# A change to a kernel

A Trainium2 kernel in raw Bass. Each change is traced through the code before it is run; then its result is given, and at the end why.

## The inputs

From the reference program:

~~~python
D_MODEL = 1024
BATCH = 1
SEQ = 1024
DEPTH = 2
N_MIXERS = 2
HEAD_DIM_A = 64
DIL_GROUPS = ((128, 1), (512, 4), (2048, 16))
HEADS_PER_GROUP_A = 6
N_HEADS_A = HEADS_PER_GROUP_A * len(DIL_GROUPS)
WIDTH_A = N_HEADS_A * HEAD_DIM_A
N_BUCKETS = 32
T5_MAX_DISTANCE = 1024
N_HEADS_B = 16
QK_NOPE_DIM = 64
QK_ROPE_DIM = 32
V_HEAD_DIM = 64
Q_LORA_RANK = 256
KV_LORA_RANK = 128
WIDTH_B = N_HEADS_B * V_HEAD_DIM
IN_B = Q_LORA_RANK + KV_LORA_RANK + QK_ROPE_DIM + WIDTH_B
ROPE_THETA = 10000.0
Q_BLOCK = 128
DEPTH_A = (DEPTH + N_MIXERS - 1) // N_MIXERS
DEPTH_B = DEPTH // N_MIXERS
DEEPNORM_ALPHA = (2.0 * DEPTH) ** 0.25
DEEPNORM_BETA = (8.0 * DEPTH) ** -0.25
LN_EPS = 1e-5
RMS_EPS = 1e-6
NEG_INF = -1e30
DA_HEADS = 4
DA_QK_DIM = 64
DA_V_DIM = 2 * DA_QK_DIM
DA_ROT_DIM = DA_QK_DIM // 4
ROPE_THETA_2 = 500000.0
RET_HEADS = 4
RET_QK_DIM = 32
RET_V_DIM = 2 * RET_QK_DIM
RET_THETA = 10000.0
RET_CHUNK = 128
POOL_GROUPS = 4
POOL_DIM = 64
IN_WIDTH = 2560
D_FF = 2816
def setup_inputs(seed=0):
    out = dict(first_inputs(seed))
    for name, value in second_inputs(seed + 1).items():
        if name != "x":
            out[name + "_2"] = value
    return out
def setup_inputs(seed=0):
    import zlib
    import numpy as np
    out = dict(_drawn_inputs(seed))
    spreads = {}
    factors = {'rel_bias': 8.0, 'ada_b': 8.0, 'b_q_norm': 8.0, 'b_w_uq': 7.866, 'b_kv_norm': 8.0}
    for name, (base, spread) in spreads.items():
        noise = np.random.default_rng([zlib.crc32(name.encode()), seed]).standard_normal(out[name].shape)
        drawn = base * np.exp(spread * noise) if base else spread * noise
        out[name] = __import__('jax').numpy.asarray(drawn.astype(out[name].dtype))
    for name, factor in factors.items():
        out[name] = (out[name] * factor).astype(out[name].dtype)
    return out
~~~

## The kernel

This version passes the check below. Parts that the changes do not touch are left out, as marked.

~~~python
import math
from contextlib import ExitStack
import numpy as np
import concourse.bass as bass
from concourse import mybir
F32 = mybir.dt.float32
F32R = mybir.dt.float32r
BF16 = mybir.dt.bfloat16
ALU = mybir.AluOpType
ACT = mybir.ActivationFunctionType
AXX = mybir.AxisListType.X
ALPHA = 4.0 ** 0.25
NS = 11
MASKED = -8e30
def host_constants():
# ... lines 16 to 40 left out
    by8 = np.arange(1024).reshape(128, 8).T.reshape(1024)
    c["k_rope8"] = np.ascontiguousarray(np.stack([natural(co[by8]), natural(si[by8])], 2))
    tab = np.ones((128, 1024), f)
    tab[64:80], tab[80:96] = co.T, co.T
    tab[96:112], tab[112:128] = -si.T, si.T
# ... lines 46 to 74 left out
        self.program, self.of = None, {}
    def up(self, name, key=None, by=1):
        assert self.of.setdefault(name, self.program) == self.program, (name, self.of[name], self.program)
        self.n[name] = self.n.get(name, 0) + by
        self.value[name, key] = self.n[name]
        return self.sems.get(name), by
    def also(self, name, key):
        self.value[name, key] = self.n[name]
    def at(self, name, key=None):
        return (name, self.value[name, key]) if self.emitting else (name, self.value.get((name, key), 0))
# ... lines 85 to 87 left out
    def then_inc(self, sem, by):
        return self
# ... lines 90 to 92 left out
    def wait_ge(self, name, value):
        if self.passed.get(name, 0) < value:
            self.passed[name] = value
            if self.e is not None:
                self.e.wait_ge(self.sig.sems[name], value)
# ... lines 98 to 101 left out
    def activation(self, *a, **k):
        return self.none if self.e is None else self.e.activation(*a, **k)
    def tensor_copy(self, *a):
        return self.none if self.e is None else self.e.tensor_copy(*a)
    def tensor_tensor(self, *a):
        return self.none if self.e is None else self.e.tensor_tensor(*a)
# ... lines 108 to 124 left out
        return self.none if self.e is None else self.e.memset(*a)
    def dma_start(self, *a):
        return self.none if self.e is None else self.e.dma_start(*a)
class Banks:
# ... lines 129 to 135 stand in the diff
        self.begin()
    def begin(self):
        self.next, self.holds, self.before = {}, {}, {}
    def take(self, key, ring):
        r = self.RINGS[ring]
        n = self.next.get(ring, 0)
        self.next[ring] = n + 1
        b = r[n % len(r)]
        self.before[key] = [self.holds[x] for x in b if x in self.holds]
        for x in b:
            self.holds[x] = key
        self.bank[key] = b[0]
        return b[0]
    def freed(self, key):
        return [self.sig.at(self.owner.get(k, "evac_a"), k) for k in self.before[key]]
    def of(self, key):
        return self.bank[key]
# ... lines 153 to 192 left out
class Kernel:
    def __init__(self, nc, I, out):
        self.nc, self.I, self.out = nc, I, out
        self.S = Signals()
        self.B = Banks(self.S)
# ... lines 198 to 202 left out
    def layout(self):
# ... lines 204 to 213 left out
        self.whi = self.place("whi", [128, NS, 512], F32R, off)
        off += NS * 2048
        self.wlo = self.place("wlo", [128, NS, 512], F32R, off)
        self.wst = self.place("wst", [128, NS, 512], F32, off)
        off += NS * 2048
# ... lines 219 to 236 left out
        self.gate = [m.new("g0", [128, 1024]), None]
        self.msh, self.msc = m.new("sh", [128, 1024]), m.new("sc", [128, 1024])
        self.gate[1] = m.new("g1", [128, 1024])
# ... lines 240 to 353 left out
        self.ua, self.ub = r.new("ua", [128, 1026]), r.new("ub", [128, 1026])
# ... lines 355 to 357 left out
        self.m5 = self.tfi[:, 3, half(1)]
        self.m1, self.u2, self.u3 = self.tfi[:, 8, 512:1024], self.tfl[:, 8, 0:512], self.tfl[:, 8, 512:1024]
# ... lines 360 to 376 left out
            self.ps = ctx.enter_context(self.nc.psum_tensor("ps", [128, 8, 512], F32))
# ... lines 378 to 411 left out
        self.S.program = program
# ... lines 413 to 490 left out
    def slot(self, key):
        return self.W[key] % NS
    def split(self, pool, key):
        s, w = self.slot(key), self.wide[key]
        pool.wait_ge(*self.S.at(f"w{s}", key))
        pool.tensor_copy(self.whi[:, s, 0:w], self.wst[:, s, 0:w]).then_inc(*self.S.up("w_hi", key))
        pool.wait_ge(*self.S.at("w_hi", key))
        pool.tensor_tensor(self.wlo[:, s, 0:w], self.wst[:, s, 0:w], self.whi[:, s, 0:w],
                           ALU.subtract).then_inc(*self.S.up("w_lo", key))
    def pe_tiles(self, pe, st, nk, items, nb, ring, terms, wkey, ready, kready=None, after=None, amid=None):
        S, B = self.S, self.B
        sizes = nb if isinstance(nb, tuple) else (nb,) * -(-len(items) // nb)
        for g, size in enumerate(sizes):
            q = sum(sizes[:g])
            group = items[q:q + size]
            end = q + size >= len(items)
            for it in group:
                B.take((st, it), ring if isinstance(ring, str) else ring[g])
            for k in range(nk):
                key = wkey(k)
                if amid is not None:
                    amid(g, k)
                for it in group:
                    b = B.of((st, it))
                    out, three = terms(it, k, self.slot(key), b)
                    pe.wait_ge(*S.at("w_lo", key))
                    if kready is not None:
                        pe.wait_ge(*kready(k, it))
                    if k == 0:
                        for event in B.freed((st, it)):
                            pe.wait_ge(*event)
                        for event in ready(it):
                            pe.wait_ge(*event)
                    for n, (x, y) in enumerate(three):
                        ins = pe.matmul(out, x, y, start=(k == 0 and n == 0), stop=(k == nk - 1 and n == 2))
                    if k == nk - 1:
                        ins.then_inc(*S.up("tile", (st, it)))
                        if end and it == group[-1]:
                            S.also("tile", ("w", key))
                    elif end and it == group[-1]:
                        ins.then_inc(*S.up("tile", ("w", key)))
            if after is not None:
                after(g)
# ... lines 534 to 555 left out
    def act_hi(self, act, key, kt, n, j, after=()):
# ... lines 557 to 560 left out
        act.activation(self.thi[:, kt:kt + n, blk(j)], src, ACT.Copy).then_inc(*self.S.up("hi", key))
# ... lines 562 to 569 left out
        S, B, ps = self.S, self.B, self.ps
# ... lines 571 to 601 left out
    def act_start(self, q):
        S, I = self.S, self.I
# ... lines 604 to 616 left out
        for h in range(2):
            for which in range(2):
                key = ("row", h, which)
                q.wait_ge(*S.at("tile", key))
                q.activation(self.mrow[0:1, half(2 * h + which)], self.ps[0:1, self.B.of(key), :],
                             ACT.Copy).then_inc(*self.B.free(key, "evac_a"))
            for k in range(4 * h, 4 * h + 4):
                q.wait_ge(*S.at("x_mod", k))
                q.activation(self.thi[:, k, :], self.xT[:, k, :], ACT.Copy).then_inc(*S.up("hi", ("x", k)))
        q.dma_start(self.gate[0][:], I["ada_b"][0, 2048:3072].partition_broadcast(128)).then_inc(*S.up("ld_ada", 0, 16))
    def dve_start(self, q):
        S, B, ps = self.S, self.B, self.ps
# ... lines 629 to 642 left out
        for h in range(2):
            for which in range(2):
# ... lines 645 to 647 left out
                q.stt(o, ps[:, B.of(col), 0:4], float(which), o, ALU.add, ALU.add).then_inc(*B.free(col, "evac_v"))
            q.wait_ge(*B.done(col))
            for k in range(4 * h, 4 * h + 4):
                x = self.xT[:, k, :]
                q.tensor_scalar(x, x, self.mc[:, 8 + k:9 + k], self.mc[:, k:k + 1], ALU.mult,
                                ALU.add).then_inc(*S.up("x_mod", k))
# ... lines 654 to 663 left out
        S, B = self.S, self.B
        key = ("ada", layer, which, h)
# ... lines 666 to 676 left out
    def dve_ada(self, q, layer, which, h):
        S, B = self.S, self.B
        key = ("ada", layer, which, h)
# ... lines 680 to 682 left out
        q.stt(o, self.ps[:, B.of(key), :], 1.0 if which == 1 else 0.0, o, ALU.add, ALU.add).then_inc(*B.free(key, "evac_v"))
# ... lines 684 to 709 left out
        S, I = self.S, self.I
# ... lines 711 to 730 left out
        S, B = self.S, self.B
# ... lines 732 to 739 left out
    def dve_second(self, q, n):
        S, B = self.S, self.B
# ... lines 742 to 744 left out
        q.stt(row, self.ps[0:1, B.of(("ar", n)), :], 1.0 if n // 2 == 1 else 0.0, row, ALU.add, ALU.add).then_inc(
            *B.free(("ar", n), "evac_v"))
    def pool_dilated(self, q):
        S = self.S
# ... lines 749 to 758 left out
    def pe_dilated(self, q, g):
        S, B, ps = self.S, self.B, self.ps
        ready = lambda it: [S.at("lo", ("x", 7))]
# ... lines 762 to 863 left out
        S = self.S
# ... lines 865 to 875 left out
        S = self.S
# ... lines 877 to 904 left out
    def act_dilated(self, q, g):
        S, B, ps = self.S, self.B, self.ps
# ... lines 907 to 911 left out
        for it in items_T(3, 4):
            key = (("aq", g), it)
            q.wait_ge(*S.at("tile", key))
            q.activation(*self.scatter_T(self.aq, g, *it, B.of(key)), ACT.Copy).then_inc(*B.free(key, "evac_a"))
        for k in range(8) if g else ():
# ... lines 917 to 919 left out
            q.activation(*self.sorted_plane(self.thi, g, k), ACT.Copy).then_inc(*S.up("perm_hi", (g, k)))
# ... lines 921 to 970 left out
    def act_values(self, q, g, t):
        key = (("av", g), t)
# ... lines 973 to 975 left out
        q.activation(self.av[:, t % 5, :], self.ps[:, self.B.of(key), 0:384], ACT.Copy).then_inc(*self.B.free(key, "evac_a"))
    def copy_pt(self, q, g, u):
        S, B, ps = self.S, self.B, self.ps
        key = ("at", g, u)
# ... lines 980 to 993 left out
    def dve_dilated(self, q, g):
        S, B, ps = self.S, self.B, self.ps
        if g == 0:
# ... lines 997 to 999 left out
            for n in range(3):
                q.wait_ge(*S.at("tile", ("tb", n)))
                q.stt(self.mk[:, n, :], ps[0:6, B.of(("tb", n)), :], 8.0, self.mk[:, n, :], ALU.mult,
                      ALU.add).then_inc(*B.free(("tb", n), "evac_v"))
# ... lines 1004 to 1015 left out
        for i in range(48 + 4):
            if i < 48:
# ... lines 1018 to 1034 left out
                q.tensor_tensor_reduce(self.sb[i % 3][:, 0:w], ps[:, B.of(key), 0:w], bv, -0.125, 3.0e38, ALU.add, ALU.min,
# ... lines 1036 to 1040 left out
            if i > 0 and i % 6 == 0:
# ... lines 1042 to 1044 left out
                q.tensor_scalar(a, a, 1.0, None, ALU.add).then_inc(*S.up("v_seq"))
# ... lines 1046 to 1049 left out
            if 3 <= i < 51 and (i - 3) % 6 == 5:
# ... lines 1051 to 1055 left out
                if g == 2:
                    if j >= 3:
                        q.wait_ge(*S.at("turned", ("T", "y", j - 3, 2)))
# ... lines 1059 to 1064 left out
    def act_y_load(self, q, j):
        if j:
            q.wait_ge(*self.S.at("turned", ("T", "y", j - 1, 1)))
# ... lines 1068 to 1073 left out
        S = self.S
# ... lines 1075 to 1083 left out
    def act_y_hi(self, q, j, n):
        self.act_hi(q, ("T", "y", j, n), *self.TURNS[n], j)
    def dve_combine(self, q, i):
        S = self.S
        def tt(o, a, b, op, key=None):
# ... lines 1089 to 1105 left out
        if (i - 8) % 6 == 0 and 0 <= j < 8:
# ... lines 1107 to 1110 left out
            tt(m, t[:, 0], t[:, 1], ALU.add)
            tt(m, m, t[:, 2], ALU.add)
# ... lines 1113 to 1123 left out
    def dve_y_lo(self, q, j, n):
        self.dve_lo(q, ("T", "y", j, n), *self.TURNS[n], j)
    def act_last_rows(self, q):
        S = self.S
# ... lines 1128 to 1130 left out
        for n, d in enumerate((self.msh, self.msc, self.gate[1])):
# ... lines 1132 to 1136 left out
    EARLY = {"a": 2, "b": 3, "m": 3, "f": 3}
# ... lines 1138 to 1152 left out
    def following(self, st):
        if st == "a":
            return [("lat", k) for k in range(8)]
# ... lines 1156 to 1162 stand in the diff
            for k in self.out_order(st):
                if st != "b" or 8 * h + k > 10:
                    self.split(q, ("wo", st, h, k))
        for key in self.following(st)[:self.EARLY[self.kind(st)]]:
            self.split(q, key)
        for t in range(8 + self.TAIL[self.kind(st)]):
            for j, n in self.rows_at(st, t):
                self.pool_row(q, st, j, n)
            if st == "b":
                for k in self.BETWEEN.get(t, ()):
                    self.split(q, ("c", 0, 3, k))
    def out_ready(self, st, j):
        if st == "a":
            return [self.B.done(("T", "y", j, 2))]
# ... lines 1177 to 1181 left out
    def pe_out(self, q, st):
# ... lines 1183 to 1198 left out
        for h in range(2):
# ... lines 1200 to 1203 left out
            self.pe_tiles(q, ("out", st, h), nk, list(range(8)), 1 if h else 4, "proj",
# ... lines 1205 to 1209 left out
    def pe_row(self, q, st, j, n, last=False):
        if n == self.TAIL[self.kind(st)] and (st != "b" or j < 3 or last):
            r = self.rows[st]
            h = r["hb"][j % len(r["hb"])]
            for i in range(2):
                self.pe_turn(q, ("T", st, j, i), [h[:, blk(4 * i + k)] for k in range(4)],
                             "tq" if self.kind(st) == "m" and j >= 5 else "tr4",
# ... lines 1217 to 1239 left out
    def act_row(self, q, st, j, n):
        S, r, kind = self.S, self.rows[st], self.kind(st)
        z = r["z"][:, j, :]
        if n == self.TAIL[kind]:
            for i in range(2):
                self.act_hi(q, ("T", st, j, i), 4 * i, 4, j)
            if st != "a" or j < 5:
                self.act_store(q, st, j)
            if kind == "f" and j + 5 < 8:
                q.wait_ge(*S.at("turned", ("T", st, j, 1)))
# ... lines 1250 to 1282 left out
        S = self.S
# ... lines 1284 to 1286 left out
    def act_out(self, q, st):
        S, I, r, kind = self.S, self.I, self.rows[st], self.kind(st)
        if kind == "a":
            q.wait_ge(*S.at("y_scaled", 7))
            q.wait_ge(*S.at("turned", ("T", "y", 7, 2)))
# ... lines 1292 to 1303 left out
        if kind == "m":
            q.dma_start(self.tfi[:, 8, 0:176], I["conv"][st[1]]).then_inc(*S.up("ld_conv", st[1], 16))
        for h in range(2):
            for t in range(8):
                if kind == "m":
                    key = (("out", st, h), t)
                    q.wait_ge(*S.at("tile", key))
                    q.activation(r["z"][:, t, half(h)], self.ps[:, self.B.of(key), :], ACT.Copy).then_inc(
# ... lines 1312 to 1318 left out
    def dve_row(self, q, st, j, n):
        S, r, kind = self.S, self.rows[st], self.kind(st)
# ... lines 1321 to 1327 left out
        if kind in "ab" and n == 0:
            q.wait_ge(*self.B.done((("out", st, 1), j)))
            q.wait_ge(*S.at(xrs, (st, j)))
            q.stt(z, xr, ALPHA, z, ALU.mult, ALU.add).then_inc(*S.up("row_x", (st, j)))
# ... lines 1332 to 1342 left out
        elif kind == "a" and n == 2:
            if j in self.POOL_SCALES:
                q.wait_ge(*S.at("row_m", (st, j)))
            else:
                q.wait_ge(*S.at("row_norm", (st, j)))
                if j >= 3:
                    q.wait_ge(*S.at("turned", ("T", st, j - 3, 1)))
                q.tensor_tensor(h, z, self.msc[:], ALU.mult).then_inc(*S.up("row_mv2", (st, j)))
                q.wait_ge(*S.at("row_mv2", (st, j)))
            q.tensor_tensor(h, h, self.msh[:], ALU.add).then_inc(*S.up("row_h", (st, j)))
        elif (kind == "b" and n == 4) or (kind in "mf" and st != ("f", 1) and n == 2):
# ... lines 1354 to 1357 left out
            if j >= 3 and kind != "f":
                q.wait_ge(*S.at("turned", ("T", st, j - 3, 1)))
            q.stt(h, z, self.stat(j, 19), r["gpre"][:], ALU.mult, ALU.mult).then_inc(*S.up("row_h", (st, j)))
        elif kind in "mf" and n == 1:
# ... lines 1362 to 1368 left out
            q.tensor_tensor(z, z, xr, ALU.add).then_inc(*S.up("row_z", (st, j)))
            q.wait_ge(*S.at("row_z", (st, j)))
    def dve_out(self, q, st):
        S, r, kind = self.S, self.rows[st], self.kind(st)
# ... lines 1373 to 1393 left out
    def pool_row(self, q, st, j, n):
        S, r, kind = self.S, self.rows[st], self.kind(st)
        z, h = r["z"][:, j, :], r["hb"][j % len(r["hb"])]
        if kind == "a" and n == 2 and j in self.POOL_SCALES:
            q.wait_ge(*S.at("row_norm", (st, j)))
            q.wait_ge(*S.at("mod_a"))
            if j >= 3:
                q.wait_ge(*S.at("turned", ("T", st, j - 3, 1)))
            q.tensor_tensor(h, z, self.msc[:], ALU.mult).then_inc(*S.up("row_m", (st, j)))
        elif (kind == "a" and n == 3) or (kind == "b" and n == 2):
# ... lines 1404 to 1409 left out
            q.tensor_tensor(z, z, r["g2"][:], ALU.add).then_inc(*S.up("row_zp", (st, j)))
    def tails(self, fn, q, st, rows=None):
# ... lines 1412 to 1427 left out
    def pe_latent(self, q):
        S = self.S
# ... lines 1430 to 1432 left out
        ready = lambda j: [self.T_ready("a", j)]
# ... lines 1434 to 1447 left out
    def act_latent(self, q):
        S, B, I, ps = self.S, self.B, self.I, self.ps
        def evac(j):
            q.wait_ge(*S.at("tile", ("lat", j)))
            q.activation(self.lat[:, j, 0:416], ps[:, B.of(("lat", j)), 0:416], ACT.Copy).then_inc(*B.free(("lat", j), "evac_a"))
# ... lines 1453 to 1461 left out
        def out(j):
# ... lines 1463 to 1471 left out
            q.activation(self.ckh[:, 0, blk(j)], ps[:, b, 256:384], ACT.Copy).then_inc(*S.up("hi", ("lt", j)))
# ... lines 1473 to 1507 left out
        S, B, ps = self.S, self.B, self.ps
# ... lines 1509 to 1545 left out
        S = self.S
# ... lines 1547 to 1569 left out
        S = self.S
# ... lines 1571 to 1616 left out
        S, B = self.S, self.B
        w = ("head", h)
        s = self.slot(w)
        key = ("piece", h, what, hf)
# ... lines 1621 to 1649 left out
    def act_piece(self, q, h, what, hf):
        S, B = self.S, self.B
        key, x, r = ("piece", h, what, hf), h % 2, half(hf)
        p = self.ps[:, B.of(key), :]
        if what == "q":
# ... lines 1655 to 1657 left out
            q.activation(self.qh[x][:, r], self.qs[:], ACT.Copy).then_inc(*S.up("hi", key))
        elif what == "k":
# ... lines 1660 to 1662 left out
            q.activation(self.kh[x][0:64, r], p[0:64, :], ACT.Copy).then_inc(*S.up("hi", key))
# ... lines 1664 to 1672 left out
        S, B = self.S, self.B
        key, x, r = ("piece", h, what, hf), h % 2, half(hf)
# ... lines 1675 to 1696 left out
        key, x, r = ("piece", h, "q", hf), h % 2, half(hf)
# ... lines 1698 to 1701 left out
        S, B, ps = self.S, self.B, self.ps
# ... lines 1703 to 1748 left out
    def act_heads(self, q):
        S, B, ps = self.S, self.B, self.ps
# ... lines 1751 to 1754 left out
        for i in range(128 + 4):
            if i % 2 == 1:
                self.act_head_exp(q, i - 1)
            if i >= 5 and i % 2 == 1:
# ... lines 1759 to 1763 left out
                q.activation(o, ps[r:r + 64, B.of(("bo", p)), :], ACT.Copy).then_inc(*S.up("b_half", p))
            if 3 <= i < 131:
# ... lines 1766 to 1768 left out
                for n in range(2):
                    key = ("bt", u, n)
                    q.wait_ge(*S.at("turned", key))
                    q.activation(self.pth[n][:, :, u % 2 * 128:u % 2 * 128 + 128],
                                 ps[:, B.of(key), :].rearrange("p (a b) -> p a b", a=4), ACT.Copy).then_inc(*S.up("hi", key))
# ... lines 1774 to 1778 left out
        for kt, hf in self.Y_ORDER:
            q.wait_ge(*S.at("b_y", 4 * (2 * kt + 1) + 3))
            q.wait_ge(*S.at("qk", ("b", 127)) if kt < 4 else S.at("turned", ("bt", 127, 1)) if kt < 7 else S.at("pv", ("b", 59)))
            q.activation(self.thi[:, kt, half(hf)], self.tfl[:, kt, half(hf)], ACT.Copy).then_inc(*S.up("hi", ("by", kt, hf)))
    def act_head_exp(self, q, u):
        S, B = self.S, self.B
# ... lines 1785 to 1795 left out
    def dve_heads(self, q):
        S, B, ps = self.S, self.B, self.ps
        for p in self.first_pieces():
            self.dve_piece(q, *p)
        for i in range(128 + 4):
            if i >= 5 and i % 2 == 1:
# ... lines 1802 to 1804 left out
                q.tensor_tensor(o[:, 0:256], ps[r, B.of(("bo", p)), 0:256], o[:, 0:256], ALU.add).then_inc(
# ... lines 1806 to 1829 left out
        for kt, hf in self.Y_ORDER:
# ... lines 1831 to 1833 left out
    def sp_mix(self, sp, l):
        S, win, prev = self.S, self.I["w_in_2"][l], self.before_mix(l)
        for i, n in enumerate(self.PARTS):
# ... lines 1837 to 1841 left out
            if i == 1:
                self.rows_stored(sp, l)
                sp.wait_ge(*S.at("turned", ("T", prev, 7, 1)))
# ... lines 1845 to 1861 left out
        S = self.S
# ... lines 1863 to 1871 left out
    def pe_mix(self, q, l):
        S, B = self.S, self.B
        prev = self.before_mix(l)
        ready = lambda j: [self.T_ready(prev, j)]
# ... lines 1876 to 1899 left out
    def act_mix(self, q, l):
        S, B, I, ps = self.S, self.B, self.I, self.ps
        prev = self.before_mix(l)
        def evac(n, j, dst):
            key = (("c", l, n), j)
            q.wait_ge(*S.at("tile", key))
            q.activation(dst, ps[:, B.of(key), 0:dst.shape[-1]], ACT.Copy).then_inc(*B.free(key, "evac_a"))
# ... lines 1907 to 1920 left out
        for n in self.PARTS:
# ... lines 1922 to 1956 left out
            if n == 5:
                for m, hf in items_T(2, 4):
                    key = (("c", l, 5), (m, hf))
                    q.wait_ge(*S.at("tile", key))
                    q.activation(self.pu[:, m, 16 + hf * 512:16 + hf * 512 + 512], ps[:, B.of(key), :], ACT.Copy).then_inc(
# ... lines 1962 to 1964 left out
    def dve_mix(self, q, l):
        S, B = self.S, self.B
# ... lines 1967 to 1985 left out
        q.wait_ge(*S.at("turned", ("T", prev, 7, 1)))
# ... lines 1987 to 2012 left out
        S, B = self.S, self.B
        key = ("lam", l)
# ... lines 2015 to 2021 left out
        S, t = self.S, self.lamt
# ... lines 2023 to 2026 left out
    def dve_lam_sum(self, q, l):
        S, B, t = self.S, self.B, self.lamt
# ... lines 2029 to 2031 left out
        q.tensor_scalar(t[:, 2:3], t[:, 2:3], -(0.8 - 0.6 * math.exp(-0.3 * l)), None, ALU.add).then_inc(*S.up("lam", l))
# ... lines 2033 to 2037 left out
        S, I = self.S, self.I
# ... lines 2039 to 2069 left out
        S, B, ps = self.S, self.B, self.ps
# ... lines 2071 to 2101 left out
        S, B, ps = self.S, self.B, self.ps
# ... lines 2103 to 2126 left out
    def act_diff(self, q, l):
        S, B, ps = self.S, self.B, self.ps
        for i in range(3, 32 + 4):
            if i < 32:
                self.act_exp(q, l, i)
            if i in self.WINDOWS:
# ... lines 2133 to 2136 left out
                q.activation(self.thi[:, 6 + m, half(hf)], ps[:, B.of(key), :], ACT.Copy, scale=self.psc[:, m:m + 1]).then_inc(
# ... lines 2138 to 2144 left out
            if 3 <= i < 35:
# ... lines 2146 to 2152 left out
                q.activation(self.aT[u % 2][:, 0:w], ps[:, B.of(key), 0:w], ACT.Copy).then_inc(*B.free(key, "evac_a"))
            if 4 <= i < 36:
# ... lines 2155 to 2159 left out
                q.activation(self.co[:, j, h, :], ps[:, B.of(key), 0:128], ACT.Copy, scale=self.cstat(u, 6)).then_inc(
# ... lines 2161 to 2172 left out
        S, B, ps = self.S, self.B, self.ps
# ... lines 2174 to 2188 left out
    def act_diff_hi(self, q, l, h):
        for n in range(2):
# ... lines 2191 to 2193 left out
            q.activation(self.thi[:, h, half(n)], self.ps[:, self.B.of(key), :], ACT.Copy, scale=self.sgm).then_inc(
                *self.S.up("hi", key))
    def dve_diff(self, q, l):
        S, B, ps = self.S, self.B, self.ps
        for i in range(32 + 4):
# ... lines 2199 to 2224 left out
            if 1 <= i < 33:
# ... lines 2226 to 2235 left out
                q.stt(a, self.p2[u % 2][:, 0:w], self.cstat(u, 7), a, ALU.mult, ALU.add).then_inc(*S.up("c_mix", (l, u)))
# ... lines 2237 to 2254 left out
        S = self.S
# ... lines 2256 to 2268 left out
    def pe_retention(self, q, l, i, step):
        S, B, ps = self.S, self.B, self.ps
# ... lines 2271 to 2280 left out
        else:
# ... lines 2282 to 2296 left out
            if i < 7:
                key = ("ru", l, i)
                b = B.take(key, "o2")
# ... lines 2300 to 2304 left out
    def act_retention(self, q, l, i, step):
        S, B, ps = self.S, self.B, self.ps
        a = i % 2
        if step == 0:
# ... lines 2309 to 2313 left out
            q.activation(self.rkt[a][:], ps[:, b, 128:256], ACT.Copy)
            for h in range(4):
                r = slice(32 * h, 32 * h + 32)
                ins = q.activation(self.qb[a][r, blk(h)], ps[r, b, 0:128], ACT.Copy)
            ins.then_inc(*S.up("ret_q", (l, i)))
        elif step == 2:
            q.wait_ge(*S.at("tile", ("ru", l, i) if i < 7 else ("ro", l, i)))
            q.activation(self.on[i], ps[:, B.of(("ro", l, i)), 0:256], ACT.Copy).then_inc(*B.free(("ro", l, i), "evac_a"))
    def dve_retention(self, q, l, i, step):
        S, B, ps = self.S, self.B, self.ps
# ... lines 2324 to 2338 left out
        else:
            if i < 7:
# ... lines 2341 to 2348 left out
                q.stt(self.state[1 - a][:], self.state[a][:], self.cd[:, 0:1], self.um[:], ALU.mult, ALU.add).then_inc(
# ... lines 2350 to 2357 left out
            step_done(q.tensor_reduce(mu, o, AXX, ALU.add))
# ... lines 2359 to 2361 left out
            q.tensor_reduce(self.vs[:, i * 4:i * 4 + 4], sq, AXX, ALU.add).then_inc(*S.up("ret_var", (l, i)))
    def pool_ret_scale(self, q, l):
        S = self.S
# ... lines 2365 to 2371 left out
    def pool_windows(self, q, l):
        S = self.S
# ... lines 2374 to 2379 left out
        for m in range(2):
# ... lines 2381 to 2385 left out
            op(q.tensor_tensor(wa[:, 16:1040], u[:, 16:1040], u[:, 15:1039], ALU.add))
            if m == 0:
                q.tensor_tensor(wb[64:128, 16:1040], wa[64:128, 16:1040], wa[64:128, 14:1038], ALU.add)
                op(q.tensor_copy(wb[0:64, 16:1040], wa[0:64, 16:1040]))
            else:
                op(q.tensor_tensor(wb[:, 16:1040], wa[:, 16:1040], wa[:, 14:1038], ALU.add))
                op(q.tensor_tensor(wa[:, 16:1040], wb[:, 16:1040], wb[:, 12:1036], ALU.add))
                q.tensor_tensor(wb[64:128, 16:1040], wa[64:128, 16:1040], wa[64:128, 8:1032], ALU.add)
# ... lines 2394 to 2398 left out
    def pe_window(self, q, l, m, hf):
        S, B = self.S, self.B
        key = ("win", l, m, hf)
        b = B.take(key, "o2")
        for event in B.freed(key):
            q.wait_ge(*event)
        q.wait_ge(*S.at("windows", (l, m)))
        q.wait_ge(*S.at("ld_pw", l))
# ... lines 2407 to 2412 stand in the diff
    LOADED = ["A22", "S3", "A11", "A12"]
    def wslot(self, s):
        if s < NS:
# ... lines 2416 to 2452 stand in the diff
                    for event in self.up_free(l, m, role):
                        sp.wait_ge(*event)
                row = 512 if role in ("A12", "A22") else 0
                col = 128 * m + (2816 if role in ("S3", "A22") else 0)
# ... lines 2457 to 2464 stand in the diff
        self.sp_hidden(sp, l, 20)
        for n in range(4):
            self.sp_features(sp, l, n)
# ... lines 2468 to 2471 left out
        for n in range(7, 44):
            if n == 8:
                self.sp_hidden(sp, l, 21)
# ... lines 2475 to 2480 left out
    def sp_hidden(self, sp, l, m):
        sp.wait_ge(*self.S.at("g_mul", (l, m)))
        sp.dma_start(self.d_h[l][m], self.tb[:]).then_inc(*self.S.up("st_h", (l, m), 16))
    def sp_down(self, sp, l, e):
        S = self.S
        k, h = e // 2 % 22, e % 2
        if e < 14:
            m, r = 20 + e // 7, self.PRODUCTS[e % 7][0]
            sp.wait_ge(*S.at("tile", (("u7", l, m), r)))
# ... lines 2490 to 2493 left out
    def sp_features(self, sp, l, n):
        S = self.S
        if n < 8:
            sp.wait_ge(*S.at("tile", (("u7", l, 21), "S2" if n < 4 else "S4")))
# ... lines 2498 to 2502 left out
    def split_slot(self, pool, s, key, hi=True):
        h, lo, raw = self.wslot(s)
        if hi:
            pool.tensor_copy(h, raw).then_inc(*self.S.up("w_hi", key))
            pool.wait_ge(*self.S.at("w_hi", key))
# ... lines 2508 to 2514 stand in the diff
        for name, a in (("T1", 0), ("T4", 4)):
            for j in range(4):
                q.wait_ge(*self.T_ready(("m", l), j))
                q.wait_ge(*S.at(f"st{j}", ("m", l)))
# ... lines 2519 to 2525 stand in the diff
                if role[0] == "A":
                    q.wait_ge(*S.at(f"w{s}", key))
                    q.wait_ge(*S.at("u_sum", (l, m, "S4")))
# ... lines 2529 to 2536 left out
        if l == 0:
            for key in self.following(("f", 0))[:self.EARLY["f"]]:
                self.split(q, key)
    def up_operand(self, name, k):
        if name[0] == "T":
# ... lines 2542 to 2544 left out
    def pe_mlp(self, q, l):
        S, B, ps = self.S, self.B, self.ps
        def ready(it):
            return [self.T_ready(("m", l), 4 * it[1] + 3)]
        def plain(it, k, s, b):
            c, r = slice(256 * (k % 2) + 128 * it[0], 256 * (k % 2) + 128 * it[0] + 128), half(it[1])
            return ps[:, b, :], ((self.whi[:, s, c], self.thi[:, k, r]), (self.whi[:, s, c], self.tlo[:, k, r]),
                                 (self.wlo[:, s, c], self.thi[:, k, r]))
        for hf in range(2):
            for m in range(2):
# ... lines 2555 to 2579 stand in the diff
                (xh, xl), w = self.up_operand(x, k), blk(k)
                for n, (a, c) in enumerate(((hi[:, w], xh), (hi[:, w], xl), (lo[:, w], xh))):
                    ins = q.matmul(self.ps[:, bank, :], a, c, start=(b not in begun and k == 0 and n == 0),
                                   stop=(k == 3 and n == 2), skip_group_check=True)
            ins.then_inc(*S.up("tile", (("u7", l, m), role)))
            begun.add(b)
    STAGED = 18
    def pe_down(self, q, l):
        S, B, ps = self.S, self.B, self.ps
        for p in range(2):
            group = range(4 * p, 4 * p + 4)
            for j in group:
                for h in range(2):
                    B.take((("fin", l), j, h), "dn")
# ... lines 2594 to 2636 left out
    def act_mlp(self, q, l):
        S, B, I, ps = self.S, self.B, self.I, self.ps
        st = ("f", l)
        def first(m, hf):
            for s, (u, t) in enumerate(((self.ua, self.ta), (self.ub, self.tb))):
                key = (("up", l, m), (s, hf))
                tile = 22 * s + m
                q.wait_ge(*S.at("tile", key))
                if m:
                    q.wait_ge(*S.at("conv", (l, m - 1, s)))
                    q.wait_ge(*S.at("st_h" if s else "g_mul", (l, m - 1)))
                q.wait_ge(*S.at("u_zero", l))
                q.wait_ge(*S.at("ld_conv", l))
                q.activation(u[:, 2 + hf * 512:514 + hf * 512], ps[:, B.of(key), :], ACT.Copy)
                q.activation(t[:, half(hf)], ps[:, B.of(key), :], ACT.Identity, scale=self.cw[:, 2, tile:tile + 1],
                             bias=self.cbi[:, tile:tile + 1]).then_inc(*B.free(key, "evac_a"))
            if hf:
                S.also("evac_a", ("tap", l, m, 0))
                S.also("evac_a", ("tap", l, m, 1))
        self.tails(self.act_row, q, ("m", l))
        first(0, 0)
        for j in range(8):
            q.wait_ge(*S.at(f"st{j}", ("m", l)))
        first(0, 1)
# ... lines 2661 to 2681 stand in the diff
            else:
                for n in range(4):
                    self.act_feature(q, l, n)
            q.wait_ge(*S.at("tile", (("u7", l, m), "A12")))
            q.wait_ge(*S.at("conv", (l, m - 1, 0)))
            q.activation(self.ua[:, 2:514], ps[:, B.of(key), :], ACT.Copy).then_inc(*B.free(key, "evac_a"))
            self.act_tap(q, l, m, 0)
        self.act_tap(q, l, 21, 1)
        self.act_gelu(q, l, 21)
# ... lines 2691 to 2704 left out
    def act_sums_hi(self, q, l, m):
        S, slots = self.S, self.up_slots(l, m)
        q.wait_ge(*S.at("u_sum", (l, m, "S4")))
        for role in ("S2", "S3", "S1", "S4"):
            h, _, raw = self.wslot(slots[role])
            q.activation(h, raw, ACT.Copy).then_inc(*S.up("s_hi", ("u7", l, m, role)))
    def act_tap(self, q, l, m, s):
        S, tile = self.S, 22 * s + m
        u, t = (self.ub, self.tb) if s else (self.ua, self.ta)
        if s:
            q.wait_ge(*S.at("u_mid", (l, m, "C22")))
            q.wait_ge(*self.B.done(("u7", l, m, 3)))
            q.wait_ge(*S.at("st_h", (l, m - 1)))
        else:
            q.wait_ge(*self.B.done(("u7", l, m, 0)))
            q.wait_ge(*self.B.done(("u7", l, m, 2)))
# ... lines 2721 to 2723 left out
    def act_gelu(self, q, l, m):
        q.wait_ge(*self.S.at("conv", (l, m, 0)))
        q.activation(self.ta[:], self.ta[:], ACT.Gelu_apprx_tanh).then_inc(*self.S.up("g_act", (l, m)))
    def act_feature(self, q, l, n):
        h, _, raw = self.hid[n % 8]
        q.wait_ge(*self.S.at(f"ld_h{n % 8}", (l, n)))
        q.activation(h, raw, ACT.Copy).then_inc(*self.S.up("h_hi", (l, n)))
# ... lines 2731 to 2734 left out
    def dve_mlp(self, q, l):
        S, B, ps = self.S, self.B, self.ps
        st = ("f", l)
        z = self.rows[st]["z"]
        q.memset(self.ua[:, 0:2], 0.0)
        q.memset(self.ub[:, 0:2], 0.0).then_inc(*S.up("u_zero", l))
        self.tails(self.dve_row, q, ("m", l))
        q.wait_ge(*self.T_ready(("m", l), 7))
        def raw(name, dst, a, b, op):
            q.tensor_tensor(dst, a, b, op).then_inc(*S.up("t_raw", (l, name)))
            q.wait_ge(*S.at("t_raw", (l, name)))
        b12, b22 = self.tx["T3"][:], self.tx["T2"][:]
        raw("B12", b12, self.thi[:, 0:4, half(1)].bitcast(F32), self.tlo[:, 0:4, half(1)].bitcast(F32), ALU.add)
        raw("B22", b22, self.thi[:, 4:8, half(1)].bitcast(F32), self.tlo[:, 4:8, half(1)].bitcast(F32), ALU.add)
        q.wait_ge(*S.at("t_early", (l, "T4")))
        raw("T1", self.tw["T1"][:], b12, self.tw["T1"][:], ALU.subtract)
# ... lines 2751 to 2757 stand in the diff
                *S.up("t_lo", (l, name)))
        for name in ("T2", "T3", "T1"):
            low(name)
# ... lines 2761 to 2767 stand in the diff
            q.wait_ge(*S.at("ld_conv", l))
            q.stt(t[:], u[:, 1:1025], self.cw[:, 1, tile:tile + 1], t[:], ALU.mult, ALU.add).then_inc(*S.up("v_seq"))
            q.wait_ge(*S.last("v_seq"))
            q.stt(t[:], u[:, 0:1024], self.cw[:, 0, tile:tile + 1], t[:], ALU.mult, ALU.add).then_inc(*S.up("conv", (l, m, s)))
        def gate(m):
            q.wait_ge(*S.at("g_act", (l, m)))
            q.wait_ge(*S.at("conv", (l, m, 1)))
            q.tensor_tensor(self.tb[:], self.tb[:], self.ta[:], ALU.mult).then_inc(*S.up("g_mul", (l, m)))
        def u2(m):
# ... lines 2777 to 2798 stand in the diff
            q.wait_ge(*S.at("tile", (("u7", l, m), "S4")))
            q.wait_ge(*S.at("conv", (l, m - 1, 0)))
            q.tensor_tensor(self.ua[:, 514:1026], ps[:, B.of(key), :], self.u2, ALU.add).then_inc(*B.free(key, "evac_v"))
        def c21(m):
            key = ("u7", l, m, 3)
            q.wait_ge(*S.at("tile", (("u7", l, m), "A22")))
            q.tensor_tensor(self.ub[:, 2:514], ps[:, B.of(key), :], self.u2, ALU.add).then_inc(*B.free(key, "evac_v"))
# ... lines 2806 to 2821 stand in the diff
            u2(m)
            gate(m - 1)
            u3(m)
            if m + 1 < self.FF:
                self.dve_up_sums(q, l, m + 1, 0)
            c22(m)
            if m + 1 < self.FF:
                self.dve_up_sums(q, l, m + 1, 1)
            if m + 1 == self.FF:
                for n in range(4):
                    self.dve_feature(q, l, n)
            c12(m)
        c21(21)
        conv(21, 0)
        conv(21, 1)
        gate(21)
# ... lines 2838 to 2853 left out
    def dve_up_sums(self, q, l, m, part=None):
        S, slots = self.S, self.up_slots(l, m)
        w = {r: self.wslot(slots[r])[2] for r in slots}
        def loaded(*roles):
            for r in roles:
                q.wait_ge(*S.at(f"w{slots[r]}", ("u7", l, m, r)))
        def put(name, a, b, op):
            if name != "S3":
                for event in self.up_free(l, m, name):
                    q.wait_ge(*event)
            q.tensor_tensor(w[name], w[a], w[b], op).then_inc(*S.up("u_sum", (l, m, name)))
        if part != 1:
            loaded("S3", "A22")
            put("S1", "S3", "A22", ALU.add)
            loaded("A11")
            q.wait_ge(*S.at("u_sum", (l, m, "S1")))
            put("S2", "S1", "A11", ALU.subtract)
        if part != 0:
            put("S3", "A11", "S3", ALU.subtract)
            loaded("A12")
            q.wait_ge(*S.at("u_sum", (l, m, "S2")))
            put("S4", "A12", "S2", ALU.subtract)
# ... lines 2876 to 2879 left out
def declare(nc, inputs):
    arrays = {n: np.ascontiguousarray(inputs[n]) for n in _INS}
    conv = np.concatenate([arrays.pop("conv_w_2"), arrays.pop("conv_b_2")[:, None]], 1)
    arrays["conv"] = np.ascontiguousarray(conv.reshape(2, 4, 44, 128).transpose(0, 3, 1, 2).reshape(2, 128, 176))
# ... lines 2884 to 2897 left out
~~~

## The check

Each version is built for the chip and then run in the instruction-level simulator with its race detector on. The run must end, and the outputs must be finite and agree with the reference within bounds. A version can fail by a data race, a semaphore race, a deadlock, NaN or inf, wrong values, a read of memory that it has not written, or a refusal by the build. The simulator fills memory that was never written with NaN and refuses most reads of bytes that still belong to an earlier tile.

## Change 1, to the kernel above

~~~diff
--- before.py
+++ after.py
@@ -129,7 +129,8 @@
     RINGS = {"proj": [(0,), (1,), (2,), (3,)], "tr4": [(4,), (5,), (6,), (7,)], "s2": [(0, 1), (2, 3)],
              "s3": [(0,), (1,)], "t3": [(2,), (3,)], "d3": [(4,), (5,)], "o3": [(6,)], "a3": [(7,)], "t2": [(4,), (5,)], "o2": [(6,), (7,)],
              "all": [(i,) for i in range(8)],
-             "up0": [(i,) for i in (0, 1, 4, 5, 2, 3, 6, 7)], "tq": [(i,) for i in (6, 7, 2, 3, 6, 7)],
+             "up0": [(i,) for i in (0, 1, 4, 5, 2, 3, 6, 7)], "up2": [(0,), (1,), (2,), (3,)],
+             "up7": [(i % 8,) for i in range(4, 12)], "up8": [(i % 8,) for i in range(4, 12)], "tq": [(i,) for i in (6, 7, 2, 3, 6, 7)],
              "dn": [(i % 8,) for i in range(4, 12)]}
     def __init__(self, sig):
         self.sig, self.owner, self.bank = sig, {}, {}
@@ -1156,7 +1157,7 @@
         if st == "b":
             return [("c", 0, 3, k) for k in range(8)]
         if st[0] == "m":
-            return [("up", st[1], m, k) for m in range(2) for k in range(4)]
+            return [("up", st[1], m, k) for m in range(self.PLAIN) for k in range(4)]
         return [("c", 1, 3, k) for k in range(8)]
     def pool_out(self, q, st):
         for h in range(2):
@@ -2407,6 +2408,7 @@
         q.matmul(self.ps[:, b, :], self.pw[:, m, :], self.wa[:, 16 + hf * 512:528 + hf * 512], start=True, stop=True).then_inc(
             *S.up("tile", key))
     FF = 22
+    PLAIN = 3
     PRODUCTS = [("A11", "B11", 0), ("S2", "T2", 1), ("S3", "T3", 3), ("S1", "T1", 2), ("A12", "B21", 0), ("S4", "B22", 2),
                 ("A22", "T4", 3)]
     HEIR = {"A11": "A22", "S2": "S3", "S3": "A11", "S1": "A12", "A12": "S1", "S4": "S2", "A22": "S4"}
@@ -2416,37 +2418,34 @@
             return self.whi[:, s, :], self.wlo[:, s, :], self.wst[:, s, :]
         return self.thi[:, s - NS, half(1)], self.tlo[:, s - NS, half(1)], self.tfl[:, s - NS, half(1)]
     def up_slots(self, l, m):
-        if m >= 4:
+        if m >= self.PLAIN + 2:
             return {self.HEIR[r]: s for r, s in self.up_slots(l, m - 2).items()}
-        slots = [[self.slot(("up", l, x, k)) for k in range(4)] for x in range(2)]
-        if m == 3:
-            free = slots[1] + [NS, NS + 1, NS + 2]
-        else:
-            free = [s for s in range(NS) if s not in slots[0] + slots[1]] + slots[0]
+        slots = [[self.slot(("up", l, x, k)) for k in range(4)] for x in range(3)]
+        free = slots[2] + [NS, NS + 1, NS + 2] if m > self.PLAIN else slots[0][1:] + slots[1]
         return dict(zip(self.LOADED + ["S1", "S2", "S4"], free))
     def up_free(self, l, m, role):
-        if m >= 4:
+        if m >= self.PLAIN + 2:
             (old,) = [r for r, x in self.HEIR.items() if x == role]
             return [self.S.at("tile", (("u7", l, m - 2), old))]
-        if m == 3:
-            return [self.S.at("tile", (("up", l, 1), (1, 1))), self.S.at("t_raw", (l, "B12"))]
-        return [self.S.at("tile", (("up", l, 0), (1, 1)))]
+        if m > self.PLAIN:
+            return [self.S.at("tile", (("up", l, 2), (1, 1))), self.S.at("t_raw", (l, "B12"))]
+        return [self.S.at("tile", (("up", l, 1), (1, 1)))]
     def down_slots(self, l):
         return [self.up_slots(l, m)[r] for m in (20, 21) for r, _, _ in self.PRODUCTS]
     def sp_mlp(self, sp, l):
         S, wu = self.S, self.I["w_up_2"][l]
-        for m in range(2):
+        for m in range(self.PLAIN):
             for kk in range(4):
                 pieces = []
                 for i in range(2):
                     r = blk(2 * kk + i)
                     pieces += [(256 * i, wu[r, blk(m)]), (256 * i + 128, wu[r, 2816 + 128 * m:2944 + 128 * m])]
                 self.load(sp, ("up", l, m, kk), pieces)
-        for m in range(2, self.FF):
+        for m in range(self.PLAIN, self.FF):
             slots = self.up_slots(l, m)
             for role in self.LOADED:
                 s = slots[role]
-                if m == 2:
+                if m == self.PLAIN:
                     for event in self.freeing.get(s, []):
                         sp.wait_ge(*event())
                 else:
@@ -2457,8 +2456,8 @@
                 sp.dma_start(self.wslot(s)[2].rearrange("p (k n) -> p k n", k=4),
                              wu[row:row + 512, col:col + 128].rearrange("(k p) n -> p k n", p=128)).then_inc(
                     *S.up(f"w{s}", ("u7", l, m, role), 16))
-            if m >= 3:
-                self.sp_hidden(sp, l, m - 3)
+            for n in (0, 1) if m == self.PLAIN else (m - 3,) if m > self.PLAIN + 1 else ():
+                self.sp_hidden(sp, l, n)
         self.sp_hidden(sp, l, 19)
         for e in range(7):
             self.sp_down(sp, l, e)
@@ -2508,7 +2507,7 @@
         pool.tensor_tensor(lo, raw, h.bitcast(F32), ALU.subtract).then_inc(*self.S.up("w_lo", key))
     def pool_mlp(self, q, l):
         S = self.S
-        for key in self.following(("m", l))[self.EARLY["m"]:]:
+        for key in self.following(("m", l))[self.EARLY["m"]:8]:
             self.split(q, key)
         self.tails(self.pool_row, q, ("m", l))
         q.wait_ge(*S.at("row_h", (("m", l), 7)))
@@ -2519,7 +2518,9 @@
             q.tensor_tensor(self.tw[name][:], self.thi[:, a:a + 4, half(0)].bitcast(F32),
                             self.tlo[:, a:a + 4, half(0)].bitcast(F32), ALU.add).then_inc(
                 *S.up("t_early", (l, name)))
-        for m in range(2, self.FF):
+        for key in self.following(("m", l))[8:]:
+            self.split(q, key)
+        for m in range(self.PLAIN, self.FF):
             slots = self.up_slots(l, m)
             for role, _, _ in self.PRODUCTS:
                 key, s = ("u7", l, m, role), slots[role]
@@ -2555,25 +2556,27 @@
                 self.pe_tiles(q, ("up", l, m), 8, [(0, hf), (1, hf)], 2, "up0", plain, lambda k: ("up", l, m, k // 2), ready)
             if hf == 0:
                 self.tails(self.pe_row, q, ("m", l))
-        for m in range(2, self.FF):
+        for hf in range(2):
+            self.pe_tiles(q, ("up", l, 2), 8, [(0, hf), (1, hf)], 2, "up2", plain, lambda k: ("up", l, 2, k // 2), ready)
+        for m in range(self.PLAIN, self.FF):
             self.pe_block(q, l, m)
         self.pe_down(q, l)
     def pe_block(self, q, l, m):
         S, B = self.S, self.B
         slots = self.up_slots(l, m)
         for b in range(4):
-            B.take(("u7", l, m, b), "all")
+            B.take(("u7", l, m, b), ("up7", "up8")[l])
         begun = set()
         for role, x, b in self.PRODUCTS:
             key, bank = ("u7", l, m, b), B.of(("u7", l, m, b))
             q.wait_ge(*S.at("w_lo", ("u7", l, m, role)))
-            if m == 2 and x[0] == "T":
+            if m == self.PLAIN and x[0] == "T":
                 q.wait_ge(*S.at("t_lo", (l, x)))
             if b not in begun:
                 for event in B.freed(key):
                     q.wait_ge(*event)
             else:
-                q.wait_ge(*(S.at("m1", (l, m)), None, S.at("u_mid", (l, m, "C22")) if m > 2 else S.at("m5", l),
+                q.wait_ge(*(S.at("m1", (l, m)), None, S.at("u_mid", (l, m, "C22")) if m > self.PLAIN else S.at("m5", l),
                             S.at("u_mid", (l, m, "U3")))[b])
             hi, lo, _ = self.wslot(slots[role])
             for k in range(4):
@@ -2661,21 +2664,24 @@
         for name in ("T3", "T2", "T1", "T4"):
             q.wait_ge(*S.at("t_raw", (l, name)))
             q.activation(self.th[name][:], self.tw[name][:], ACT.Copy).then_inc(*S.up("t_hi", (l, name)))
-        self.act_sums_hi(q, l, 2)
+        self.act_sums_hi(q, l, self.PLAIN)
         self.act_gelu(q, l, 0)
-        for m in range(2, self.FF):
-            if m > 2:
+        first(1, 0)
+        first(1, 1)
+        self.act_gelu(q, l, 1)
+        for m in range(self.PLAIN, self.FF):
+            if m > self.PLAIN:
                 self.act_tap(q, l, m - 1, 1)
             key = ("u7", l, m, 0)
             q.wait_ge(*S.at("tile", (("u7", l, m), "A11")))
-            if m > 2:
+            if m > self.PLAIN:
                 q.wait_ge(*B.done(("u7", l, m - 1, 1)))
             q.activation(self.m1, ps[:, B.of(key), :], ACT.Copy).then_inc(*S.up("m1", (l, m)))
-            if m == 2:
-                q.wait_ge(*S.at("tile", (("u7", l, 2), "S1")))
-                q.activation(self.m5, ps[:, B.of(("u7", l, 2, 2)), :], ACT.Copy).then_inc(*S.up("m5", l))
-                first(1, 0)
-                first(1, 1)
+            if m == self.PLAIN:
+                q.wait_ge(*S.at("tile", (("u7", l, m), "S1")))
+                q.activation(self.m5, ps[:, B.of(("u7", l, m, 2)), :], ACT.Copy).then_inc(*S.up("m5", l))
+                first(2, 0)
+                first(2, 1)
             self.act_gelu(q, l, m - 1)
             if m + 1 < self.FF:
                 self.act_sums_hi(q, l, m + 1)
@@ -2751,7 +2757,7 @@
         raw("T3", self.tw["T3"][:], b22, b12, ALU.subtract)
         raw("T2", self.tw["T2"][:], b22, self.tw["T1"][:], ALU.subtract)
         raw("T4", self.tw["T4"][:], self.tw["T4"][:], self.tw["T2"][:], ALU.subtract)
-        self.dve_up_sums(q, l, 2)
+        self.dve_up_sums(q, l, self.PLAIN)
         def low(name):
             q.wait_ge(*S.at("t_hi", (l, name)))
             q.tensor_tensor(self.tl[name][:], self.tw[name][:], self.th[name][:].bitcast(F32), ALU.subtract).then_inc(
@@ -2761,7 +2767,7 @@
         def conv(m, s):
             u, t = (self.ub, self.tb) if s else (self.ua, self.ta)
             tile = 22 * s + m
-            if m < 2:
+            if m < self.PLAIN:
                 q.wait_ge(*S.at("evac_a", ("tap", l, m, s)))
             else:
                 q.wait_ge(*S.at("tap", (l, m, s)))
@@ -2777,22 +2783,22 @@
             key = ("u7", l, m, 1)
             q.wait_ge(*S.at("tile", (("u7", l, m), "S2")))
             q.wait_ge(*S.at("m1", (l, m)))
-            if m > 2:
+            if m > self.PLAIN:
                 q.wait_ge(*B.done(("u7", l, m - 1, 3)))
             q.tensor_tensor(self.u2, ps[:, B.of(key), :], self.m1, ALU.add).then_inc(*B.free(key, "evac_v"))
         def u3(m):
             q.wait_ge(*S.at("tile", (("u7", l, m), "S3")))
             q.wait_ge(*B.done(("u7", l, m, 1)))
-            if m > 2:
+            if m > self.PLAIN:
                 q.wait_ge(*S.at("u_mid", (l, m - 1, "C22")))
             q.tensor_tensor(self.u3, ps[:, B.of(("u7", l, m, 3)), :], self.u2, ALU.add).then_inc(*S.up("u_mid", (l, m, "U3")))
         def c22(m):
             q.wait_ge(*S.at("tile", (("u7", l, m), "S1")))
             q.wait_ge(*S.at("u_mid", (l, m, "U3")))
             q.wait_ge(*S.at("conv", (l, m - 1, 1)))
-            if m == 2:
+            if m == self.PLAIN:
                 q.wait_ge(*S.at("m5", l))
-            q.tensor_tensor(self.ub[:, 514:1026], ps[:, B.of(("u7", l, m, 2)), :] if m > 2 else self.m5, self.u3, ALU.add).then_inc(
+            q.tensor_tensor(self.ub[:, 514:1026], ps[:, B.of(("u7", l, m, 2)), :] if m > self.PLAIN else self.m5, self.u3, ALU.add).then_inc(
                 *S.up("u_mid", (l, m, "C22")))
         def c12(m):
             key = ("u7", l, m, 2)
@@ -2806,16 +2812,20 @@
         conv(0, 0)
         conv(0, 1)
         gate(0)
-        u2(2)
-        u3(2)
         low("T4")
-        self.dve_up_sums(q, l, 3)
         conv(1, 0)
         conv(1, 1)
-        c22(2)
         gate(1)
-        c12(2)
-        for m in range(3, self.FF):
+        p = self.PLAIN
+        u2(p)
+        u3(p)
+        self.dve_up_sums(q, l, p + 1)
+        conv(2, 0)
+        conv(2, 1)
+        c22(p)
+        gate(2)
+        c12(p)
+        for m in range(p + 1, self.FF):
             c21(m - 1)
             conv(m - 1, 0)
             conv(m - 1, 1)
~~~

### Trace

1. The hunks, in order.
 - Rings: new "up2" (banks 0 to 3), "up7" and "up8" (4,5,6,7,0,1,2,3).
 - `following`: an "m" stage lists 12 "up" keys, not 8.
 - `PLAIN = 3`; `up_slots`, `up_free` recast for first blocks 3 and 4.
 - `sp_mlp`: 12 plain loads, blocks from 3, hidden stores regrouped.
 - `pool_mlp`: keys [3:8] before the tails, [8:] after `t_early`.
 - `pe_mlp`/`pe_block`: a third plain tile on "up2", blocks on the new rings.
 - `act_mlp`: `first(1, ...)`, gelu(1) come earlier; `first(2, ...)` takes the place after `m5`.
 - `dve_mlp`: the order is changed around conv(1), gate(1), block 3, conv(2), gate(2).

2. Slots. `slot` is `W[key] % NS`, NS = 11. Taking W as consecutive over loads and c as the first slot, m=0 has c..c+3, m=1 c+4..c+7, and m=2 c+8, c+9, c+10 and c again. Question: do blocks 3 and 4 collide with these? Block 3 takes `slots[0][1:] + slots[1]`: A22 c+1, S3 c+2, A11 c+3, A12 c+4, S1 c+5, S2 c+6, S4 c+7. Block 4 takes `slots[2] + [NS, NS + 1, NS + 2]`: A22 c+8, S3 c+9, A11 c+10, A12 c, S1 to S4 in the extra three. Seven each, 14 distinct slots. Block 5 inherits from 3 by `HEIR` because `m >= self.PLAIN + 2`.

3. The second use of slot c. The load of ("up", l, 2, 3) lands where ("up", l, 0, 0) was. `load` is left out; the m == PLAIN branch shows that `self.freeing` holds release events per slot, and `pe_tiles` posts `S.up("tile", ("w", key))` on the final use of a key. Both hf trips post it and the later posting overwrites the value. The existing rings wrapped the same 11 slots through `load`; that its body waits on freeing is not visible but is what the dictionary exists for. That load then awaits `pe_tiles` of m=0, hf=1, which needs the tails; nothing in the tails is shown to need SP work placed behind it.

4. Release of slots for block 3. DVE `put("S1")` waits `tile (("up", l, 1), (1, 1))`. PE matmuls complete in program order, so m=0 and m=1 are fully read. ACT `act_sums_hi(3)` and Pool's A splits wait `u_sum S4`, which follows S1 through S2. Loaded roles wait on their own `freeing`. Closed.

5. Release for block 4. `up_free` gives tile (("up", l, 2), (1, 1)) and `t_raw B12`. The extra slots are `thi[:, 0..2, half(1)]`, with `tlo` and `tfl` alike. Readers of that half: plain tiles with hf=1, now including m=2, and raw B12. Both are awaited. B22 stays in k 4 to 7, untouched. The m=4 loads on SP use the same events. No gap there.

6. PSUM for the plain tiles. "up0" over hf0: m0 0,1 and m1 4,5; hf1: m0 2,3 and m1 6,7. "up2": hf0 0,1 and hf1 2,3, whose last holders are ("up", l, 0) hf0 and hf1. `B.freed` awaits ACT `first(0, 0)` and `first(0, 1)`, both ahead of any block wait on ACT. No cycle.

7. PSUM for the blocks. Block 3 takes 4 to 7, held by ("up", l, 1): freed by `first(1, ...)`. Block 4 takes 0 to 3, held by m=2: freed by `first(2, ...)`. Block 21 takes 4 to 7. There are 19 blocks, 76 takes, and 76 % 8 = 4, so a shared ring would start layer 1 at bank 0; the separate name "up8" starts it at 4. "all" loses 80 takes per layer, a multiple of 8. "dn" begins at 4 after block 21, as it did.

8. Deadlock, DVE against ACT. DVE: sums(3), low T2, T3, T1, conv(0), gate(0), low T4, conv(1), gate(1), u2(3), u3(3), sums(4), conv(2), c22, gate(2), c12. ACT: T copies, sums_hi(3), gelu(0), first(1), gelu(1), m1(3), m5, first(2), gelu(2), sums_hi(4). sums(3) needs the block 3 loads, which need only plain tiles 0 and 1. `first(1)` needs conv(0), g_mul 0 and st_h 0. gate(1) needs gelu(1), which needs conv(1, 0). u2(3) needs m1. All of these lie ahead.

9. Does st_h come in time? SP at m=3: four loads, then hidden 0 and 1; at m=4 none; at m=5 hidden 2; at m=21 hidden 18; then 19, 20, 21. Each once. `first(2)` with s=1 awaits st_h 1, and hidden 1 needs only gate(1). sums(4) on DVE needs the m=4 loads behind hidden 1, and gate(1) precedes sums(4). conv(2) awaits `first(2, 1)`, which awaits up2, conv(1), st_h 1: none behind sums(4). `act_tap(3, 1)` awaits st_h 2, behind the m=5 loads; those await block 3 tiles such as S1, which need m1, m5 and U3(3), all earlier. No cycle.

10. Pool order. Keys [8:] are split before block 3's operands, and after `t_early`, which needs T_ready and the row stores. PE needs w_lo of m=2 after plain tile 1, so it merely stalls. `w_lo` counts rise in Pool's program order, matching the calls. `pool_out` splits only the first 3.

11. Bank reuse inside block 3. PE order is A11 (b0), S2 (b1), S3 (b3), S1 (b2), A12 after m1, S4 after m5, A22 after U3. `c22(3)` reads m5, not the bank, so S4 may accumulate. In m > 3 the wait is u_mid C22. `begun` gives one start per bank, so the zero-region clear, which the Trainium skill's PSUM page says covers the whole bank, harms no other group.

12. Buffers ua, ub, ta, tb. `first(2)` with s=0 awaits conv(1, 0) and g_mul 1; with s=1 conv(1, 1) and st_h 1. `c22(3)` awaits conv(2, 1), `c12(3)` conv(2, 0), and ACT's `ua[:, 2:514]` write awaits conv(2, 0). conv(2) takes the `evac_a` "tap" branch since 2 < PLAIN, and `first(2, 1)` records that key. Closed.

13. The down stage. Blocks 20 and 21 still cover all 14 slots, but now block 20 owns the three extra ones: stepping HEIR eight times from block 4, A11 of block 20 sits in NS+2. `sp_down` waits the tile by role, matching the slot. Late down weights may now lie in `thi[:, 2, half(1)]`, which the f rows 4 to 7 overwrite through `act_hi`; that copy follows a PE turn, and PE matmuls complete in order, so turns queued behind the down matmuls cover it. The releases for later raw loads are left out (lines 2468 to 2480 and 2490 to 2493), so this stays a residual risk.

14. Weighing. No certain fault is met. The riskiest new access is the block 4 write to the extra slots while plain tile 2 still reads `thi` and `tlo`; it is closed by `return [self.S.at("tile", (("up", l, 2), (1, 1))), self.S.at("t_raw", (l, "B12"))]`. Next is the wrapped load into slot c, resting on `load`. If something fails, a race in the unseen down releases is the likeliest form. The forecast is a pass.

Verdict before the run: it passes the check (chance of passing: 82 in 100).

### Result

The version passed the check. It also gave the right result on a Trainium2 chip.

## Why change 1 passed

A near version deadlocked:

~~~text
DeadlockException: Deadlock detected!
simulate(): machine quiescent with 43 timeline(s) still parked — deadlock:
  core 0 I-1680: parked on SemWait { wait: SyncWait { sync_type: semaphore, id: 132, ant_name: Some("tile"), wait_mode: sem_ge_imm, wait_value: Some(1050), wait_reg: None }, receive_overhead_ns: 0 }
  core 0 I-20290: parked on SemWait { wait: SyncWait { sync_type: semaphore, id: 146, ant_name: Some("evac_a"), wait_mode: sem_ge_imm, wait_value: Some(481), wait_reg: None }, receive_overhead_ns: 29 }
[cut]
~~~

From that version to this one:

~~~diff
--- before.py
+++ after.py
@@ -131,5 +131,5 @@
              "all": [(i,) for i in range(8)],
              "up0": [(i,) for i in (0, 1, 4, 5, 2, 3, 6, 7)], "up2": [(0,), (1,), (2,), (3,)],
-             "up7": [(i % 8,) for i in range(4, 12)], "tq": [(i,) for i in (6, 7, 2, 3, 6, 7)],
+             "up7": [(i % 8,) for i in range(4, 12)], "up8": [(i % 8,) for i in range(4, 12)], "tq": [(i,) for i in (6, 7, 2, 3, 6, 7)],
              "dn": [(i % 8,) for i in range(4, 12)]}
     def __init__(self, sig):
@@ -2566,5 +2566,5 @@
         slots = self.up_slots(l, m)
         for b in range(4):
-            B.take(("u7", l, m, b), "up7")
+            B.take(("u7", l, m, b), ("up7", "up8")[l])
         begun = set()
         for role, x, b in self.PRODUCTS:
~~~

The likeliest place to break was PSUM phase in layer 1. `take` counts a ring's uses over both layers. Blocks 3 to 21 are 19, with 4 takes each: 76, and 76 % 8 = 4. With one ring "up7", layer 0's block 3 gets banks 4 to 7, but layer 1's gets 0 to 3, last held by plain tile 2.

That closes a cycle. PE, before A11 of block 3, waits through `B.freed(key)` for `first(2, 0)` to empty bank 0. On ACT, `first(2, 0)` stands after `q.wait_ge(*S.at("tile", (("u7", l, m), "A11")))`, which that matmul must satisfy. The near version's message fits: one instruction is parked on "evac_a", another on "tile". It names no engines or keys, so the pairing is likely, not stated.

`("up7", "up8")[l]` gives layer 1 a fresh ring starting at bank 4. For its banks, block 3 then waits only for `first(1, ...)`, which ACT issues before the block loop. Block 4 takes banks 0 to 3 after `first(2, ...)`.

The rule comes from the code: a bank's next taker must not precede, through its waits, the evacuation of the last holder. Simulator and chip both ran this version correctly; no chip run of the near version is shown.

The trace in hindsight. Step 7 decided it: it counted 76 takes, found the remainder 4, and saw that "a shared ring would start layer 1 at bank 0". It did not follow that shared ring to the PE and ACT cycle; the near version's run ended in a deadlock that fits it. Step 8 set out the ACT order that makes the phase matter. One clause of step 9 is false: it says that block 3 tiles such as S1 need m1, m5 and U3(3). The m=5 loads await A11, S2, S3 and S1 of block 3, and `PRODUCTS` makes each of these the first in its bank, so `pe_block` has them wait on `B.freed(key)` and on none of the three; only A12, S4 and A22 wait for those. The loads are released earlier than step 9 says, so its finding of no cycle stands.

Step 3 rested on the left-out `load`, step 2 on an assumed consecutive W, and step 13 on left-out release lines and a guess about late down weights. The pass in the simulator's race detector settles those doubts there; the right result on the chip is one more observation, though no proof of every ordering.

To carry over. When a change alters how many tiles per layer draw from a PSUM ring whose position carries over, count takes modulo the ring's length for each layer, and check that each bank's last holder is evacuated before any wait on its new taker.
